# A change to a kernel

A Trainium2 kernel in raw Bass. Each change is traced through the code before it is run; then its result is given, and at the end why.

## The inputs

From the reference program:

~~~python
D_MODEL = 1024
BATCH = 1
SEQ = 256
DEPTH = 2
CHUNK = 64
PLE_DIM = 256
EPS = 1e-6
NEG_INF = -1e30
RET_HEADS = 4
RET_QK_DIM = 64
RET_V_DIM = 128
RET_ROPE_THETA = 10000.0
CA_HEADS = 8
CA_HEAD_DIM = 64
CA_BACK_CHUNKS = 8
CA_MAX_REL = 128
SW_Q_HEADS = 16
SW_KV_HEADS = 2
SW_HEAD_DIM = 64
SW_WINDOW = 128
SW_BACK_CHUNKS = SW_WINDOW // CHUNK - 1
ROPE_THETA = 500000.0
ROPE_DIM = SW_HEAD_DIM // 4
MOE_GROUPS = 4
MOE_EXPERTS_PER_GROUP = 4
MOE_TOP_K = 2
MOE_D_FF = 512
N_EVEN = (DEPTH + 1) // 2
N_ODD = DEPTH // 2
EVEN_IN_WIDTH = 2 * RET_HEADS * RET_QK_DIM + 2 * RET_HEADS * RET_V_DIM + 3 * CA_HEADS * CA_HEAD_DIM
EVEN_MIX_WIDTH = RET_HEADS * RET_V_DIM + CA_HEADS * CA_HEAD_DIM
ODD_IN_WIDTH = (SW_Q_HEADS + 2 * SW_KV_HEADS) * SW_HEAD_DIM
ODD_MIX_WIDTH = SW_Q_HEADS * SW_HEAD_DIM
kernel_name = "hybrid_streaming_retention_chunkattn_swa_hmoe"
~~~

The reference program's inputs, by name, type and shape:

~~~text
x: float32 [1, 256, 1024]
p: float32 [2, 1, 256, 256]
norm_mix: float32 [2, 1024]
norm_ffn: float32 [2, 1024]
norm_ple: float32 [2, 1024]
final_norm: float32 [1024]
even_w_in: float32 [1, 1024, 3072]
even_ret_gn: float32 [1, 512]
even_rel_bias: float32 [1, 8, 257]
even_w_out: float32 [1, 1024, 1024]
odd_w_qkv: float32 [1, 1024, 1280]
odd_b_qkv: float32 [1, 1280]
odd_sinks: float32 [1, 16]
odd_w_out: float32 [1, 1024, 1024]
odd_b_out: float32 [1, 1024]
moe_w_group: float32 [2, 1024, 4]
moe_b_group: float32 [2, 4]
moe_w_router: float32 [2, 1024, 4, 4]
moe_b_router: float32 [2, 4, 4]
moe_w_gate: float32 [2, 4, 4, 1024, 512]
moe_w_up: float32 [2, 4, 4, 1024, 512]
moe_w_down: float32 [2, 4, 4, 512, 1024]
ple_w_proj: float32 [2, 256, 1024]
ple_w_gate: float32 [2, 1024, 1024]
~~~

## The kernel

This version passes the check below. Parts that the changes do not touch are left out, as marked.

~~~python
from contextlib import ExitStack
import numpy as np
import concourse.bass as bass
from concourse import mybir
F32 = mybir.dt.float32
F32R = mybir.dt.float32r
I32 = mybir.dt.int32
ALU = mybir.AluOpType
ACT = mybir.ActivationFunctionType
AX = mybir.AxisListType
P = 128
D = 1024
KD = D // P
SEQ = 256
TT = SEQ // P
EPS = 1e-6
NEG = -1e30
CHUNK = 64
# ... lines 19 to 25 left out
G, E = 4, 4
NE = G * E
# ... lines 28 to 31 left out
SLOTS = 2 * SEQ
LAST = SLOTS - BLK
# ... lines 34 to 38 left out
U_GATE0, U_HALVES0, U_QKV, U_OUT1 = 60, 62, 63, 65
# ... lines 40 to 47 left out
def place_units():
    slot, before, landed, second = {}, {}, {}, {}
    last, firsts, seconds = {}, [0] * NSLOT, [0] * NSLOT
    def place(n, s):
        slot[n], before[n] = s, last.get(s)
        last[s] = n
        firsts[s] += 32 if n in (U_OUT1, U_OUT1 + 1) else 16
# ... lines 55 to 62 left out
    for u0, after, slots in ((U_MOE0, U_GATE0, BETWEEN_SLOTS), (U_MOE1, U_GATE1, END_SLOTS)):
        for q, n in enumerate(n for n in expert_units(u0) if n not in OUTSIDE):
            place(n, MOE_SLOTS[q % NSLOT])
        for n, s in enumerate(slots):
            place(after + n, s)
# ... lines 68 to 75 stand in the diff
    c[:, C_ID:C_ID + P] = np.eye(P)
    c[:, C_LOW:C_LOW + P] = i[:, None] < i[None, :]
    c[:, C_ONE:C_ONE + P] = 1.0
    first = i < CHUNK
    c[:, C_M0:C_M0 + P] = np.where(first[:, None] & ~first[None, :], NEG, 0.0)
    c[:, C_LESS:C_LESS + 16] = (np.arange(4)[None, :] < np.arange(4)[:, None]).reshape(16)
    def rotary(dim, theta):
        half = dim // 2
        inv = np.float32(theta) ** (-np.arange(half, dtype=np.float32) / np.float32(half))
        ang = (np.arange(SEQ, dtype=np.float32)[:, None] * inv[None, :]).astype(np.float32)
        co, si = np.cos(ang), np.sin(ang)
        tile = lambda a: a.reshape(TT, P, dim).transpose(1, 0, 2).reshape(P, TT * dim)
        return tile(np.concatenate([co, co], 1)), tile(np.concatenate([-si, si], 1))
    c[:, C_COSR:C_COSR + 128], c[:, C_SINR:C_SINR + 128] = rotary(64, 10000.0)
# ... lines 90 to 95 stand in the diff
        g = 1.0 - 2.0 ** (-5.0 - h)
        seen = (q // CHUNK)[None, :] >= (i // CHUNK)[:, None]
        dec[:, n] = np.where(seen, g ** np.abs(q[None, :] - i[:, None]), 0.0) * HD ** -0.5
    return c, dec.reshape(P, RH * SEQ).astype(np.float32)
# ... lines 100 to 125 left out
def build(nc, x, p, norm_mix, norm_ffn, norm_ple, final_norm, even_w_in, even_ret_gn, even_rel_bias, even_w_out,
# ... lines 127 to 131 left out
    with ExitStack() as ctx:
        def sb(name, shape, dt=F32):
            return ctx.enter_context(nc.sbuf_tensor(name, shape, dt))
        named = {}
        def sem(name):
            if name not in named:
                named[name] = ctx.enter_context(nc.semaphore(name))
            return named[name]
        W = sb("weights", [P, NSLOT, UN])
        H = sb("residual", [P, TT, D])
        XB = sb("normalised", [P, 2 * TT * D])
# ... lines 143 to 149 stand in the diff
        NSK = sb("minus_sinks", [P, SH])[:, :]
        HALF = sb("minus_half", [P, 8])
        RT = sb("router_temps", [P, 480])
        TBL = sb("block_table", [1, 17 + 2 * MAXOV], I32)
# ... lines 154 to 157 left out
        SROW = sb("token_slots", [P, 2, SEQ])[:, :, :]
        WROW = sb("token_gates", [P, 2, SEQ])[:, :, :]
        YS = sb("expert_outputs", [P, 2, FF], F32R)
        ACTO = sb("hidden_turned_odd", [P, KF, BLK])[:, :, :]
        ACTT = (sb("hidden_turned", [P, KF, BLK])[:, :, :], ACTO)
        SPREAD = sb("spread_gates", [P, 2 * SEQ])[:, :]
        PTMP = SPREAD[:, 0:SEQ]
        PT2 = sb("scatter_onehots", [P, 2, SEQ], F32R)
        TH, US = (sb(name, [P, 256])[:, :] for name in ("gate_tanh", "hidden"))
        AG = C[:, C_COSR:C_COSR + 256]
        PHT = sb("gather_onehots", [P, TT, SLOTS], F32R)
        with nc.sbuf_tensor("ple_weights_first", [P, D], F32) as WP0:
            pass
        XE = sb("expert_rows", [P, 2, KD, BLK])
        XO = XE[:, 0, :, :]
        XD = sb("weights_rest", [P, 2 * D])
        WP1 = XD[:, D:2 * D]
# ... lines 175 to 180 stand in the diff
        B = [ctx.enter_context(nc.psum_tensor(f"bank{n}", [P, 512], F32)) for n in range(8)]
        XT = XB[:, TT * D:2 * TT * D].rearrange("p (k s) -> p k s", k=KD)
        ident = C[:, C_ID:C_ID + P]
        def ar(a, b):
            return AR[:, a:b]
        SCR = W[:, 6:8, :].rearrange("p n u -> p (n u)")
        AQT = ar(0, 1024).rearrange("p (c s) -> p c s", c=4)
        AKT = ar(1024, 2048).rearrange("p (c s) -> p c s", c=4)
        AV = ar(2048, 3072).rearrange("p (t n) -> p t n", t=TT)
        RT4 = ar(3072, 4096).rearrange("p (c s) -> p c s", c=4)
        RVV = ar(4096, 5120).rearrange("p (t n) -> p t n", t=TT)
        GATE = ar(5120, 6144).rearrange("p (t n) -> p t n", t=TT)
# ... lines 193 to 195 left out
        STG = [XB[:, n * 1024:(n + 1) * 1024].rearrange("p (t n) -> p t n", t=TT) for n in range(2)]
# ... lines 197 to 206 left out
        BNS = RT[:, 0:48].rearrange("p (t h n) -> p t h n", t=TT, h=RH)
        BNA = RT[:, 48:64].rearrange("p (t h n) -> p t h n", t=TT, h=RH)
        BNE = RT[:, 64:72]
        BNR = RT[:, 72:80]
        HR0 = RT[:, 180:182]
        QR0 = RT[:, 182:184]
        RSTD_ROW = RT[:, 184:440]
        Q1 = ar(5120, 7168).rearrange("p (t n) -> p t n", t=TT)
        Q1T = ar(0, 2048).rearrange("p (c s) -> p c s", c=8)
        KV = ar(2048, 2560).rearrange("p (t n) -> p t n", t=TT)
        KDUP = ar(2560, 3072).rearrange("p (t g r n) -> p t g r n", t=TT, g=SKV, r=2)
        RB1 = ar(3072, 3648).rearrange("p (t h n) -> p t h n", t=TT, h=SH + SKV)
        VM = ar(3648, 3776)
        BQ = ar(3840, 5120)
        BO = ar(3840, 4864)
        K1T = ar(7168, 7680).rearrange("p (g s) -> p g s", g=SKV)
        K1M = ar(7680, 7936).rearrange("p (g s) -> p g s", g=SKV)
        SC1 = [XB[:, 512 * n:512 * n + 512] for n in range(2)]
        PT1 = [ar(5120 + 512 * n, 5632 + 512 * n) for n in range(2)]
        JUNK = XB[:, 1024:2048]
# ... lines 227 to 232 stand in the diff
        PINT = ar(6656, 7168).rearrange("p (k s) -> p k s", k=2)
        PIN = ar(6144, 6656).rearrange("p (t n) -> p t n", t=TT)
        WPL = (WP0[:, :], WP1)
        SIDE = ((XB[:, 0:512], XB[:, 512:1024]), (ar(6144, 6656), XB[:, 3584:4096]))
        THG = ar(0, 2048).rearrange("p (t n) -> p t n", t=TT)
        FW = ar(4096, 5120)
# ... lines 239 to 244 stand in the diff
            return bank[:, :].rearrange("p (k s) -> p k s", k=4)
        def h_done(event, t):
            return 4 * event + 2 * t + 2
        def unit(n):
            return W[:, SLOT[n], :]
        def used(n):
# ... lines 251 to 262 left out
            if n < U_OUT1:
                return "qkv_ready", 5 + n - U_QKV
            return "out1_ready", 3 + n - U_OUT1
# ... lines 266 to 278 left out
        def _(sp):
# ... lines 280 to 288 left out
            def cols(n, w, a, width=512):
# ... lines 290 to 299 left out
            def load(srcs, e, m, dst, done):
                s = srcs[m][e]
                if m < 2:
                    sp.dma_start(dst, s.rearrange("(p k) f -> p (k f)", p=P)).then_inc(done, 16)
                else:
                    sp.dma_start(dst.rearrange("p (j n) -> p j n", j=2), s.rearrange("(j p c) d -> p j (c d)", j=2, c=2))\
                        .then_inc(done, 16)
            def experts(l, u0):
                srcs = (wg_d, wu_d, wd_d)
                def load_half(e, m, n, half, done):
# ... lines 310 to 314 left out
                    sp.dma_start(dst, src).then_inc(done, 16)
                def half_reusable(n, half):
                    m = BEFORE[n]
                    before = [(l0, *divmod(m - u, 3)) for l0, u in ((0, U_MOE0), (1, U_MOE1))
# ... lines 319 to 322 left out
                    else:
                        l0, e0, m0 = before[0]
                        done = ("y_halves", "y_ready") if m0 == 2 else ("gate_up_halves", "gate_up_ready")
                        sp.wait_ge(sem(done[half]), NE * l0 + e0 + 1)
# ... lines 327 to 338 left out
                for e in range(NE):
                    if e == 3:
# ... lines 341 to 343 left out
                        sp.dma_start(side_product[l, :, 0, :], XB[:, 0:D]).then_inc(sem("side_first_stored"), 16)
# ... lines 345 to 391 left out
            for quarter in range(4):
                if quarter == 2:
                    sp.dma_start(H[:, 1, :], x[0, P:SEQ, :]).then_inc(sem("x1_landed"), 16)
# ... lines 395 to 397 left out
            sp.dma_start(C[:, P:], const[:, P:]).then_inc(sem("const_landed"), 16)
# ... lines 399 to 416 left out
            paired_rows(U_OUT1, odd_w_out[0], 0)
            paired_rows(U_OUT1 + 1, odd_w_out[0], 512)
# ... lines 419 to 421 left out
            sp.dma_start(out[0, tok(0), :], OUTB[:, 0, :]).then_inc(sem("stored"), 16)
            sp.wait_ge(sem("out_ready"), 2)
            sp.dma_start(out[0, tok(1), 512:D], OUTB[:, 1, 512:D]).then_inc(sem("stored"), 16)
            sp.wait_ge(sem("stored"), 48)
        @block.gpsimd
        def _(pool):
# ... lines 428 to 430 left out
            def power(kn):
                for t in range(TT):
                    pool.wait_ge(sem("ms_ready"), 2 * kn + t + 1)
                    pool.tensor_tensor(rstd(kn, t), ST[:, kn, 2 + t:3 + t], HALF[:, 0:1], ALU.pow)\
# ... lines 435 to 446 left out
            for l in range(2):
                pool.dma_start(WR[:, l, :, 0:4], moe_w_group[l].rearrange("(p k) g -> p k g", p=P)).then_inc(small, 16)
                pool.dma_start(WR[:, l, :, 4:20],
                               moe_w_router[l].rearrange("(p k) g e -> p k (g e)", p=P)).then_inc(small, 16)
                pool.dma_start(BR[:, l, 0:4], bcast(moe_b_group[l:l + 1, :])).then_inc(small, 16)
                pool.dma_start(BR[:, l, 4:20], bcast(moe_b_router[l:l + 1].rearrange("l g e -> l (g e)")))\
                    .then_inc(small, 16)
            pool.dma_start(SK[:, :], bcast(odd_sinks)).then_inc(small, 16)
            pool.wait_ge(sem("bias_moved"), 16)
            pool.dma_start(BIAS, toeplitz(skewed)).then_inc(sem("bias_moved"), 16)
            def side_rows(l):
# ... lines 458 to 464 stand in the diff
                          allow_small_or_imprecise_dtypes=True).then_inc(sem("iota_ready"), 1)
                pool.wait_ge(sem("moe_ready"), 2 * (l + 1))
                if l == 0:
# ... lines 468 to 485 left out
        def _(pe):
            def transposes(kn, t, banks):
# ... lines 488 to 491 left out
                for half in range(2):
                    for kk in range(4):
                        mm = pe.transpose(B[banks[half]][:, tok(kk)], H[:, t, 4 * half + kk:D:KD], ident)
                    mm.then_inc(sem("hT_ready"), 1)
# ... lines 496 to 513 stand in the diff
                for k in range(2 * quarter, 2 * quarter + 2):
                    mm = pe.matmul(B[0][:, :], XT[:, k, tok(0)], w[:, k, :], start=(k == 0), stop=(k == KD - 1))
                return mm
            def in_unit(u, t):
# ... lines 518 to 522 left out
            def turned_unit(u, pair):
# ... lines 524 to 527 left out
                w = unit(U_IN + u).rearrange("p (k n) -> p k n", k=KD)
                for c in range(2):
                    for k in range(KD):
                        mm = pe.matmul(B[2 * (u % 2) + pair][:, c * SEQ:(c + 1) * SEQ], w[:, k, tok(2 * pair + c)],
                                       XT[:, k, :], start=(k == 0), stop=(k == KD - 1))
                mm.then_inc(sem("in_ready"), 1)
            def rstd_row():
                for t in range(TT):
                    mm = pe.matmul(B[4][:, tok(t)], rstd(0, t).to_broadcast([P, P]), ident, start=True, stop=True)
                mm.then_inc(sem("rqk_turned"), 1)
            def turn(src, banks, name):
                for c in range(4):
                    for t in range(TT):
                        mm = pe.transpose(B[banks[c // 2]][:, (c % 2) * SEQ + t * P:(c % 2) * SEQ + (t + 1) * P],
# ... lines 542 to 544 left out
            def turn_rows(src, t, bank, name):
                for c in range(4):
                    mm = pe.transpose(B[bank][:, tok(c)], src[:, t, c * P:(c + 1) * P], ident)
# ... lines 548 to 669 left out
            project_rows(U_OUT0 + 1, 0, 1, "out0_ready")
            mixed0(1)
            def experts(l, u0):
                kn, out, done = 3 * l + 1, (U_OUT0, U_OUT1)[l], f"out{l}_ready"
# ... lines 674 to 682 stand in the diff
                        for t in range(TT):
                            mm = pe.transpose(B[1][:, k * SEQ + t * P:k * SEQ + (t + 1) * P], PIN[:, t, k * P:(k + 1) * P], ident)
                    mm.then_inc(sem("pT_ready"), 1)
                def side_part(t, half, k):
                    mm = pe.matmul(B[4 + 2 * t + half][:, :], PINT[:, k, tok(t)], WPL[k][:, half * 512:(half + 1) * 512],
                                   start=(k == 0), stop=(k == 1))
                    if k == 1:
                        mm.then_inc(sem("side_ready"), 1)
                if l == 0:
                    project_rows(out, 1, 2, done)
# ... lines 693 to 722 stand in the diff
                def gathered(group, t):
                    if group == 0:
                        pe.wait_ge(sem("onehots_ready"), 2 * l + t + 1)
                    if group == 0 or t == 1:
                        pe.wait_ge(sem("hs_low"), 3 * l + 1 + t * (group + 1))
                    for k in range(4 * group, 4 * group + 4):
                        if group == 1 and t == 0:
                            pe.wait_ge(sem("side_copied"), 4 * l + k - 3)
                        for part in range(2):
                            mm = pe.matmul(B[k][:, :], HSP[part][:, t, k:D:KD], PH[:, t, :], start=(t + part == 0),
# ... lines 733 to 735 left out
                def spread():
# ... lines 737 to 739 left out
                    for c in range(4):
                        pe.matmul(B[6][:, tok(c)], RT[:, 404 + c:405 + c].to_broadcast([P, P]), ident, start=True, stop=True)
                    for c in range(4):
                        mm = pe.matmul(B[7][:, tok(c)], RT[:, 86 + c:87 + c].to_broadcast([P, P]), ident, start=True, stop=True)
                    mm.then_inc(sem("srow_ready"), 1)
                def gate_up(bank, rows, slots, second, halves, parts=(0, 1)):
                    for k in range(4 * parts[0], 4 * parts[-1] + 4):
                        if k == KD // 2:
                            second()
                        for j in range(2):
                            a = k * FF + j * (FF // 2)
                            mm = pe.matmul(bank[j * BLK:(j + 1) * BLK, :].rearrange("p (m f) -> p m f", m=2), rows[:, k, :],
                                           W[:, slots, a:a + FF // 2], start=(k == 0), stop=(k == KD - 1))
                        if k == KD // 2 - 1 and halves is not None:
# ... lines 754 to 861 left out
                    n = u0 + 3 * e
                    pe.wait_ge(sem("xe_ready"), NE * l + e + 1)
                    gate_up(B[gu_bank(e)], XE[:, e], pair(n), lambda: wait_second(n, n + 1), None, (1,))\
                        .then_inc(sem("gate_up_ready"), 1)
# ... lines 866 to 873 stand in the diff
                first_rows(0)
                gathered(1, 1)
                first_rows(1)
                other_rows(0)
# ... lines 878 to 883 left out
                with pe.If(novf > 0):
                    pe.wait_ge(sem("ys_low_ready"), NE * (l + 1))
                    pe.drain().then_inc(ov_sem(l, "used"), 1)
                    with pe.Fori(0, novf) as b:
                        pe.wait_ge(ov_sem(l, "landed"), b * 48 + 48)
                        ov_wait(pe, l, b, "rows")
                        gate_up(B[4], XO, slice(0, 2), lambda: None, None).then_inc(ov_sem(l, "products"), 1)
# ... lines 891 to 903 left out
            def ple(l, gate, halves):
                kn = 3 * l + 2
                def gate_part(n, t, half):
                    pe.wait_ge(sem("xT_by_act" if half else "xT_by_dve"), 2 * kn + t + 1)
                    project_part(gate + n, t, gate_bank(t, n), half, "pg_ready")
# ... lines 909 to 1034 left out
        def _(act):
# ... lines 1036 to 1043 left out
            def xt_evac(kn, t, bank):
                act.wait_ge(sem("hT_ready"), 2 * (2 * kn + t) + 2)
                for kk in range(4):
                    i = act.activation(XT[:, 4 + kk, tok(t)], B[bank][:, tok(kk)], ACT.Copy, scale=NW[:, kn, 4 + kk:5 + kk])
                i.then_inc(sem("xT_by_act"), 1)
# ... lines 1049 to 1062 left out
            def in_evac(u):
                act.wait_ge(sem("rstd_ready"), 2)
                act.wait_ge(sem("in_ready"), 2 * u + 2)
                act.activation(dst[u][:, 1, :], B[2 * (u % 2) + 1][:, :], ACT.Copy, scale=rstd(0, 1)).then_inc(sem("in_by_act"), 1)
# ... lines 1067 to 1086 left out
            def mix_evac0(t):
                act.wait_ge(sem("pv0_ready"), 2 + 4 * t)
                copy(XT[:, 4:8, tok(t)], quad(B[7])).then_inc(sem("mix0T_by_act"), 1)
# ... lines 1090 to 1112 left out
            def experts(l, u0):
                kn = 3 * l + 1
                for t in range(TT):
                    squares(kn, t)
                    xt_evac(kn, t, 5 + 2 * t)
                    act.wait_ge(sem(f"out{l}_ready"), 3)
                    act.wait_ge(sem("rstd_ready"), 2 * kn + t + 1)
                    act.activation(HSP[0][:, t, :], H[:, t, :], ACT.Copy, scale=rstd(kn, t)).then_inc(sem("hs_high"), 1)
# ... lines 1121 to 1127 left out
                def rows(e, off=None, part=slice(0, KD), done="xe_ready"):
# ... lines 1129 to 1132 left out
                    copy(XE[:, e % 2, part], XS[:, part, bass.ds(off, BLK)]).then_inc(sem(done), 1)
# ... lines 1134 to 1143 left out
                for half in range(2):
# ... lines 1145 to 1150 left out
                    if half == 0:
                        act.wait_ge(sem("g_below_max"), l + 1)
                        act.activation(RT[:, 20:28], RT[:, 20:28], ACT.Exp).then_inc(sem("g_exp"), 1)
                        act.wait_ge(sem("second_below_first"), l + 1)
                        act.activation(RT[:, 84:86], RT[:, 84:86], ACT.Exp).then_inc(sem("second_exp"), 1)
# ... lines 1156 to 1193 left out
            def gate_tanh(l, t, half):
                act.wait_ge(sem("rstd_ready"), 2 * (3 * l + 2) + t + 1)
                act.wait_ge(sem("pg_ready"), 4 * l + 2 * t + half + 1)
                act.activation(THG[:, t, half * 512:(half + 1) * 512], B[gate_bank(t, half)][:, :], ACT.Tanh,
                               scale=rstd(3 * l + 2, t)).then_inc(sem("pg_tanh"), 1)
# ... lines 1199 to 1209 left out
            def q_evac(t, bank):
                act.wait_ge(sem("q1_turned"), 2 * t + 2)
                copy(Q1T[:, 4:8, tok(t)], quad(B[bank])).then_inc(sem("q1T_by_act"), 1)
# ... lines 1213 to 1228 left out
            def mix_evac(t):
                act.wait_ge(sem("pv1_ready"), 4 * t + 4)
                copy(XT[:, 1:KD:2, tok(t)], quad(B[1 + 6 * t])).then_inc(sem("mix1T_by_act"), 1)
# ... lines 1232 to 1269 left out
            act.activation(OUTB[:, 1, 0:512], OUTB[:, 1, 0:512], ACT.Copy, scale=rstd(6, 1)).then_inc(sem("out_by_act"), 1)
            act.wait_ge(sem("out_by_act"), 1)
            act.dma_start(out[0, tok(1), 0:512], OUTB[:, 1, 0:512]).then_inc(sem("stored"), 16)
        @block.vector
        def _(dve):
            steps = [0]
            def then(ins):
                steps[0] += 1
                ins.then_inc(sem("dve_steps"), 1)
                dve.wait_ge(sem("dve_steps"), steps[0])
            def mean_square(kn, t):
                times = 4.0 if kn in (2, 5) else 1.0
                dve.wait_ge(sem("squares_ready"), 2 * kn + t + 1)
                dve.tensor_scalar(ST[:, kn, 2 + t:3 + t], ST[:, kn, t:t + 1], times / D, times * EPS, ALU.mult, ALU.add)\
                    .then_inc(sem("ms_ready"), 1)
            def xt_evac(kn, t, bank):
                dve.wait_ge(sem("hT_ready"), 2 * (2 * kn + t) + 1)
                dve.tensor_tensor(XT[:, 0:4, tok(t)], quad(B[bank]), NW[:, kn, 0:4].unsqueeze(2).to_broadcast([P, 4, P]),
                                  ALU.mult).then_inc(sem("xT_by_dve"), 1)
            def add_rows(t, half, bank):
                hh = H[:, t, half * 512:(half + 1) * 512]
                dve.tensor_tensor(hh, hh, B[bank][:, :], ALU.add).then_inc(sem("h_updates"), 1)
# ... lines 1292 to 1295 left out
            dve.tensor_scalar(ident, PT0[0][:, 0:P], 0.0, None, ALU.is_equal).then_inc(sem("start_set"), 1)
            dve.wait_ge(sem("first_norm_landed"), 16)
            for t in range(TT):
                xt_evac(0, t, 4 + 2 * t)
                if t == 0:
                    dve.wait_ge(sem("rel_moved"), 16)
                    dve.tensor_copy(REL[:, 384 + 127:384 + REL_W], REL[:, 256:0:-1]).then_inc(sem("start_set"), 1)
                    dve.tensor_copy(REL[:, 384:384 + 127], REL[:, 256:257].to_broadcast([CH, 127])).then_inc(sem("start_set"), 1)
                mean_square(0, t)
            dve.wait_ge(sem("const_landed"), 16)
# ... lines 1306 to 1311 stand in the diff
                dve.wait_ge(sem("in_ready"), 7 + pair)
                dve.wait_ge(sem("rqk_turned"), 3)
                dve.tensor_tensor(AKT[:, 2 * pair:2 * pair + 2, :], B[2 + pair][:, :].rearrange("p (c s) -> p c s", c=2),
                                  RSTD_ROW[:, :].unsqueeze(1).to_broadcast([P, 2, SEQ]), ALU.mult)\
                    .then_inc(sem("in_by_dve"), 1)
            def in_evac(u):
                dve.wait_ge(sem("in_ready"), 2 * u + 1)
                dve.tensor_scalar(dst[u][:, 0, :], B[2 * (u % 2)][:, :], rstd(0, 0), None, ALU.mult).then_inc(sem("in_by_dve"), 1)
            def scale0(g):
# ... lines 1321 to 1331 left out
                dve.tensor_reduce(SM[:, t, h0:h0 + 2 * nh - 1:2], sc, AX.X, ALU.max, negate=True)\
                    .then_inc(sem("max0_ready"), 1)
            def normalise0(g):
# ... lines 1335 to 1341 left out
                dve.tensor_tensor(sc, sc, sums.unsqueeze(2).to_broadcast([P, nh, 512 // nh]), ALU.mult)\
                    .then_inc(sem("p0_scaled"), 1)
            def rotate(t):
                cosr = C[:, C_COSR + 64 * t:C_COSR + 64 * t + 64].unsqueeze(1).to_broadcast([P, 8, 64])
                sinr = C[:, C_SINR + 64 * t:C_SINR + 64 * t + 64]
# ... lines 1347 to 1350 left out
                dve.tensor_tensor(tmp[:, :, 0:32], raw[:, :, 32:64], sinr[:, 0:32].unsqueeze(1).to_broadcast([P, 8, 32]),
                                  ALU.mult)
                then(dve.tensor_tensor(tmp[:, :, 32:64], raw[:, :, 0:32],
                                       sinr[:, 32:64].unsqueeze(1).to_broadcast([P, 8, 32]), ALU.mult))
# ... lines 1355 to 1403 left out
            for t in range(TT):
                for h in range(RH):
                    c = slice(h * RV, (h + 1) * RV)
                    i = dve.tensor_scalar(RET[:, t, c], B[6 + t][:, c], BNA[:, t, h, 0:1], BNR[:, 4 * t + h:4 * t + h + 1],
                                          ALU.subtract, ALU.mult)
# ... lines 1409 to 1412 left out
            then(dve.tensor_tensor(BIAS[:, :, 128:256], BIAS[:, :, 128:256],
                                   C[:, C_M0:C_M0 + P].unsqueeze(1).to_broadcast([P, CH, P]), ALU.add))
# ... lines 1415 to 1431 left out
            def experts(l, u0):
                kn = 3 * l + 1
                def rows_low(t, a=0, b=KD):
                    cols = lambda ap: ap.rearrange("p (m k) -> p m k", k=KD)[:, :, a:b]
                    dve.wait_ge(sem("hs_high"), 2 * l + t + 1)
# ... lines 1437 to 1510 stand in the diff
                def rows_evac(k):
                    dve.wait_ge(sem("rows_ready"), 8 * l + k + 1)
                    dve.tensor_scalar(XS[:, k, :], B[k][:, :], NW[:, kn, k:k + 1], None, ALU.mult).then_inc(sem("rows_by_dve"), 1)
# ... lines 1514 to 1516 left out
                then(dve.tensor_reduce(GX, LG, AX.X, ALU.max))
                dve.tensor_tensor(GB, LG, wide(GX, 4), ALU.subtract).then_inc(sem("g_below_max"), 1)
                then(dve.tensor_tensor(SLT, O1, LE, ALU.mult))
                then(dve.tensor_reduce(M1, SLT, AX.X, ALU.add))
                then(dve.tensor_tensor(SLT, O2, LE, ALU.mult))
                then(dve.tensor_reduce(M2, SLT, AX.X, ALU.add))
                dve.tensor_tensor(SEC, M2, M1, ALU.subtract).then_inc(sem("second_below_first"), 1)
                dve.wait_ge(sem("g_exp"), l + 1)
                then(dve.tensor_reduce(GS, GB, AX.X, ALU.add))
# ... lines 1526 to 1531 left out
                def row_slots(oc, start, first, end, valid, tmp):
                    then(dve.tensor_scalar(oc, start, C[:, C_PM:C_PM + 1], None, ALU.add))
                    dve.tensor_tensor(valid, oc, first, ALU.is_ge)
                    then(dve.tensor_tensor(tmp, oc, end, ALU.is_lt))
                    then(dve.tensor_tensor(valid, valid, tmp, ALU.mult))
                    then(dve.scalar_tensor_tensor(out=oc, in0=oc, scalar=1.0, in1=valid, op0=ALU.add, op1=ALU.mult))
                    then(dve.tensor_scalar(oc, oc, 1.0, None, ALU.subtract))
                row_slots(OC, OFW, OFF, CI, MK, MK2)
                def hidden_turned(par, done):
                    dve.tensor_copy(ACTT[par].rearrange("p f s -> p (f s)"), B[6][:, 0:KF * BLK]).then_inc(done, 1)
                def stepped(ins, done):
                    if done is None:
                        then(ins)
                    else:
                        ins.then_inc(done[0], 1)
                        dve.wait_ge(done[0], done[1])
                def slot_gates(par, col, spread=None, gates=None):
                    stepped(dve.scalar_tensor_tensor(out=SPREAD, in0=SROW.rearrange("p c s -> p (c s)"), scalar=col,
                                                     in1=WROW.rearrange("p c s -> p (c s)"), op0=ALU.is_equal, op1=ALU.mult),
                            spread)
                    stepped(dve.tensor_reduce(GATES[:, par:par + 1], SPREAD, AX.X, ALU.add), gates)
                def onehots(par, col, done, first=None):
                    stepped(dve.tensor_scalar(PTMP, SROW[:, 0, :], col, None, ALU.is_equal), first)
                    dve.scalar_tensor_tensor(out=PT2[:, par, :], in0=SROW[:, 1, :], scalar=col, in1=PTMP,
                                             op0=ALU.is_equal, op1=ALU.add).then_inc(done, 1)
                def hidden_rows(par, gu, done):
                    dve.scalar_tensor_tensor(out=US, in0=AG, scalar=GATES[:, par:par + 1], in1=gu[:, 256:512],
                                             op0=ALU.mult, op1=ALU.mult).then_inc(done, 1)
                def low_part(bank, par, done):
                    dve.tensor_tensor(PHT[:, par, :], bank[:, :], YS[:, par, :].bitcast(F32), ALU.subtract).then_inc(done, 1)
# ... lines 1562 to 1591 left out
                        slot_gates((e + 1) % 2, OC[:, e + 1:e + 2])
                for e in range(6):
                    step(e)
                blocks = IOTA16[:, 0:MAXOV].unsqueeze(2).to_broadcast([P, MAXOV, NE])
# ... lines 1596 to 1601 stand in the diff
                                                  op0=ALU.is_gt, op1=ALU.add))
                then(dve.tensor_tensor_scan(NI, ones, NBK, 0.0, ALU.mult, ALU.add))
                then(dve.tensor_tensor(NBK, NI, NBK, ALU.subtract))
                then(dve.tensor_tensor(valid, blocks, wide_e(NBK), ALU.is_ge))
                then(dve.tensor_tensor(grid, blocks, wide_e(NI), ALU.is_lt))
                then(dve.tensor_tensor(valid, valid, grid, ALU.mult))
                then(dve.tensor_tensor(grid, valid, experts, ALU.mult))
                then(dve.tensor_reduce(OVE, grid, AX.X, ALU.add))
                then(dve.tensor_tensor(grid, valid, wide_e(CI), ALU.mult))
                then(dve.tensor_reduce(OVR, grid, AX.X, ALU.add))
                then(dve.tensor_tensor(grid, blocks, wide_e(NBK), ALU.subtract))
                then(dve.scalar_tensor_tensor(out=grid, in0=grid, scalar=float(BLK), in1=wide_e(OFF),
                                              op0=ALU.mult, op1=ALU.add))
                then(dve.tensor_tensor(grid, grid, valid, ALU.mult))
                then(dve.tensor_reduce(OVO, grid, AX.X, ALU.add))
                then(dve.tensor_scalar(OVO, OVO, float(BLK), None, ALU.add))
                then(dve.tensor_scalar(OVW, OVO, float(LAST), None, ALU.min))
                dve.tensor_copy(TBL[0:1, 16:17], NI[one, NE - 1:NE])
                dve.tensor_copy(TBL[0:1, 17:17 + MAXOV], OVW[one])
                dve.tensor_copy(TBL[0:1, 17 + MAXOV:17 + 2 * MAXOV], OVE[one]).then_inc(sem("table_ready"), 1)
# ... lines 1622 to 1676 left out
            def qkv_add(t, m):
                bank, width = ((4, 5, 0), (6, 7, 1))[t][m], (512, 512, 256)[m]
# ... lines 1679 to 1702 left out
            def turned_q(t, bank):
                dve.wait_ge(sem("q1_turned"), 2 * t + 1)
                dve.tensor_copy(Q1T[:, 0:4, tok(t)], quad(B[bank])).then_inc(sem("q1T_by_dve"), 1)
            def turned_k(t, bank):
# ... lines 1707 to 1710 left out
                dve.tensor_copy(K1T[:, :, tok(t)], kt).then_inc(sem("k1T_copied"), 1)
# ... lines 1712 to 1736 left out
            def mix_evac(t):
                dve.wait_ge(sem("pv1_ready"), 4 * t + 3)
                dve.tensor_copy(XT[:, 0:KD:2, tok(t)], quad(B[6 * t])).then_inc(sem("mix1T_by_dve"), 1)
# ... lines 1740 to 1817 left out
            dve.tensor_scalar(OUTB[:, 1, 512:768], OUTB[:, 1, 512:768], rstd(6, 1), None, ALU.mult).then_inc(sem("out_ready"), 1)
# ... lines 1819 to 1837 left out
~~~

## The check

Each version is built for the chip and then run in the instruction-level simulator with its race detector on. The run must end, and the outputs must be finite and agree with the reference within bounds. A version can fail by a data race, a semaphore race, a deadlock, NaN or inf, wrong values, a read of memory that it has not written, or a refusal by the build. The simulator fills memory that was never written with NaN and refuses most reads of bytes that still belong to an earlier tile.

## Change 1, to the kernel above

~~~diff
--- before.py
+++ after.py
@@ -68,8 +68,8 @@
     return slot, before, landed, second
 SLOT, BEFORE, LANDED, SECOND = place_units()
 C_ID, C_LOW, C_ONE, C_M0, C_LESS = 0, 128, 256, 384, 512
-C_COSR, C_SINR, C_COSO, C_SINO, C_REV, C_PM = 528, 656, 784, 816, 848, 852
-C_N = 853
+C_COSR, C_SINR, C_COSO, C_SINO, C_REV, C_PM, C_SEL = 528, 656, 784, 816, 848, 852, 853
+C_N = 873
 def constants():
     c = np.zeros((P, C_N), np.float32)
     i = np.arange(P)
@@ -90,6 +90,7 @@
     c[:, C_COSO:C_COSO + 32], c[:, C_SINO:C_SINO + 32] = rotary(ROT, 500000.0)
     c[:, C_REV:C_REV + 4] = [4, 3, 2, 1]
     c[:, C_PM] = i % BLK
+    c[:, C_SEL:C_SEL + 20] = (i % 32)[:, None] == np.arange(20)[None, :]
     dec = np.zeros((P, RH, SEQ), np.float64)
     q = np.arange(SEQ)
     for n, h in enumerate((0, 2, 1, 3)):
@@ -143,7 +144,8 @@
         C = sb("constants", [P, C_N])
         NW = sb("norm_weights", [P, 6, KD])
         GN = sb("ret_gn", [P, 4])
-        WR = sb("router_weights", [P, 2, KD, 20])
+        WRP = sb("router_weights", [P, 2 * KD * 20 + 12])
+        WR = WRP[:, 0:2 * KD * 20].rearrange("p (l k n) -> p l k n", l=2, k=KD)
         BR = sb("router_bias", [P, 2, 20])
         SK = sb("sinks", [P, SH])
         ST = sb("norm_stats", [P, 7, 6])
@@ -175,6 +177,9 @@
         GATES = sb("slot_gates", [P, 2])
         ZERO = sb("zero_column", [P, 1], F32R)
         IOTA16 = RT[:, 0:NE]
+        LSB = RT[:, 184:184 + SEQ]
+        CI, OFF = RT[:, 364:380], RT[:, 380:396]
+        SUMS0, SUMS1 = RT[:, 244:292], RT[:, 292:308]
         LASTSQ, FIRSTSQ = RT[:, 0:1], RT[:, 1:2]
         SM = RT[:, 80:144].rearrange("p (n h) -> p n h", n=4)
         ES = RT[:, 144:176].rearrange("p (t h) -> p t h", t=TT)
@@ -227,6 +232,7 @@
         XS = XB[:, 0:KD * SLOTS].rearrange("p (k s) -> p k s", k=KD)
         IOTA = XB[:, 2048:2048 + SLOTS]
         TMP = XB[:, 2560:3584].rearrange("p (t s) -> p t s", t=TT)
+        COMPARED = [ar(4096 + 160 * t, 4256 + 160 * t).rearrange("p (n i j) -> p n i j", n=G + 1, i=E) for t in range(TT)]
         PH = PHT[:, :, :]
         HSP = [HL[:, part] for part in range(2)]
         GRID = [SPREAD[:, n * 128:(n + 1) * 128] for n in range(2)]
@@ -239,6 +245,8 @@
         OUTB = ar(5120, 7168).rearrange("p (t n) -> p t n", t=TT)
         def rstd(kn, t):
             return ST[:, kn, 4 + t:5 + t]
+        def chosen(t):
+            return RT[:, 101 + 17 * t:117 + 17 * t]
         def tok(t):
             return slice(t * P, (t + 1) * P)
         def quad(bank):
@@ -458,7 +466,7 @@
                 pool.wait_ge(*((sem("ret_turned"), 2), (sem("q1_turned"), 4))[l])
                 pool.dma_start(PIN, p[l, 0].rearrange("(t p) d -> p t d", p=P)).then_inc(sem("p_landed"), 16)
             def experts(l):
-                pool.wait_ge(sem("logits_ready"), l + 1)
+                pool.wait_ge(sem("logit_parts"), 2 * l + 2)
                 pool.iota(IOTA, [[1, SLOTS]], base=0, channel_multiplier=0,
                           allow_small_or_imprecise_dtypes=True).then_inc(sem("iota_ready"), 1)
                 pool.iota(IOTA16, [[1, NE]], base=0, channel_multiplier=0,
@@ -496,18 +504,19 @@
             def xt_ready(kn, t):
                 pe.wait_ge(sem("xT_by_dve"), 2 * kn + t + 1)
                 pe.wait_ge(sem("xT_by_act"), 2 * kn + t + 1)
-            def project_part(n, t, bank, half, done, width=512, first=0):
-                if half == 0:
+            def project_part(n, t, bank, half, done, steps=(0, 4), width=512, first=0):
+                if half == 0 and steps[0] == 0:
                     s, v = landed(n)
                     pe.wait_ge(s, v)
                 w = unit(n)[:, first:first + KD * width].rearrange("p (k n) -> p k n", k=KD)
-                for k in range(half, KD, 2) if n in (U_OUT1, U_OUT1 + 1) else range(4 * half, 4 * half + 4):
+                ks = range(half, KD, 2) if n in (U_OUT1, U_OUT1 + 1) else range(4 * half, 4 * half + 4)
+                for k in ks[steps[0]:steps[1]]:
                     mm = pe.matmul(B[bank][:, 0:width], XT[:, k, tok(t)], w[:, k, :], start=(k == 0), stop=(k == KD - 1))
-                if half == 1:
+                if half == 1 and steps[1] == 4:
                     mm.then_inc(sem(done), 1)
             def project_rows(n, t, bank, done, width=512, first=0):
                 for half in range(2):
-                    project_part(n, t, bank, half, done, width, first)
+                    project_part(n, t, bank, half, done, (0, 4), width, first)
             def first_quarter(quarter):
                 pe.wait_ge(first_unit_landed(quarter), 16)
                 w = unit(U_IN).rearrange("p (k n) -> p k n", k=KD)
@@ -674,9 +683,14 @@
                 def logits(t, half):
                     pe.wait_ge(sem("xT_by_act" if half else "xT_by_dve"), 2 * kn + t + 1)
                     for k in range(4 * half, 4 * half + 4):
-                        mm = pe.matmul(B[0][:, t * 20:(t + 1) * 20], XT[:, k, tok(t)], WR[:, l, k, :],
-                                       start=(k == 0), stop=(k == KD - 1))
-                    return mm
+                        a, q = 20 * (KD * l + k), slice(32 * (k % 4), 32 * (k % 4) + 32)
+                        mm = pe.matmul(B[0][q, tok(t)], WRP[:, a:a + 32], XT[:, k, tok(t)], start=(half == 0), stop=(half == 1))
+                    if half == 1:
+                        mm.then_inc(sem("logit_parts"), 1)
+                def whole_logits(t):
+                    pe.wait_ge(sem("logits_moved"), 2 * l + t + 1)
+                    pe.matmul(B[0][:, SEQ + 20 * t:SEQ + 20 * t + 20], LSB[:, tok(t)], C[:, C_SEL:C_SEL + 20],
+                              start=True, stop=True).then_inc(sem("logits_ready"), 1)
                 def side_turned():
                     pe.wait_ge(sem("p_landed"), 16 * (l + 1))
                     for k in range(2):
@@ -693,30 +707,37 @@
                 transposes(kn, 0, (4, 5))
                 if l == 0:
                     project_part(out + 1, 1, 3, 0, done)
-                side_turned()
-                if l == 0:
                     pe.wait_ge(sem("small_landed"), 15 * 16)
+                    pe.wait_ge(sem("start_set"), 7)
+                else:
+                    side_turned()
                 logits(0, 0)
                 logits(0, 1)
-                project_part(out + 1, 1, 3, 1, done)
+                if l == 0:
+                    side_turned()
+                project_part(out + 1, 1, 3, 1, done, (0, 2))
+                whole_logits(0)
+                project_part(out + 1, 1, 3, 1, done, (2, 4))
                 pe.wait_ge(sem("pT_copied"), l + 1)
                 pe.wait_ge(sem("side_weights_landed"), 32 * (l + 1))
                 side_part(0, 0, 0)
                 transposes(kn, 1, (6, 7))
                 side_part(0, 0, 1)
                 logits(1, 0)
-                logits(1, 1).then_inc(sem("logits_ready"), 1)
+                logits(1, 1)
                 side_part(0, 1, 0)
+                whole_logits(1)
+                low, one = C[:, C_LOW:C_LOW + P], C[:, C_ONE:C_ONE + P]
+                pe.wait_ge(sem("chosen"), 3 * l + 1)
+                pe.matmul(B[1][:, 0:3 * NE], one, SUMS0, start=True, stop=False)
+                pe.matmul(B[1][:, 0:NE], low, chosen(0), start=False, stop=False)
                 side_part(0, 1, 1)
                 side_part(1, 0, 0)
-                pe.wait_ge(sem("chosen"), l + 1)
-                M = RT[:, 100:132].rearrange("p (t e) -> p t e", t=TT)
-                low, one = C[:, C_LOW:C_LOW + P], C[:, C_ONE:C_ONE + P]
-                pe.matmul(B[2][:, 0:NE], one, M[:, 0, :], start=True, stop=False)
-                pe.matmul(B[2][:, 0:NE], one, M[:, 1, :], start=False, stop=True).then_inc(sem("counts_ready"), 1)
-                pe.matmul(B[1][:, 0:NE], low, M[:, 0, :], start=True, stop=True)
-                pe.matmul(B[1][:, NE:2 * NE], one, M[:, 0, :], start=True, stop=False)
-                pe.matmul(B[1][:, NE:2 * NE], low, M[:, 1, :], start=False, stop=True).then_inc(sem("ranks_ready"), 1)
+                pe.wait_ge(sem("chosen"), 3 * l + 2)
+                pe.matmul(B[1][:, NE:2 * NE], low, chosen(1), start=False, stop=False)
+                pe.wait_ge(sem("chosen"), 3 * l + 3)
+                pe.matmul(B[1][:, 0:3 * NE].rearrange("p (n e) -> p n e", n=3), one,
+                          SUMS1.unsqueeze(1).to_broadcast([P, 3, NE]), start=False, stop=True).then_inc(sem("ranks_ready"), 1)
                 side_part(1, 0, 1)
                 side_part(1, 1, 0)
                 side_part(1, 1, 1)
@@ -866,8 +887,6 @@
                 gathered(0, 0)
                 gathered(0, 1)
                 gathered(1, 0)
-                if l == 0:
-                    pe.wait_ge(sem("start_set"), 6)
                 pe.wait_ge(sem("rows_by_act"), 4 * l + 2)
                 pe.wait_ge(sem("rows_by_dve"), 4 * l + 2)
                 open_sums(0)
@@ -1306,6 +1325,7 @@
             dve.wait_ge(sem("rstd_ready"), 2)
             dve.tensor_scalar(QR0, ST[:, 0, 4:6], HD ** -0.5, None, ALU.mult)
             dve.tensor_scalar(HR0, ST[:, 0, 4:6], 0.5, None, ALU.mult).then_inc(sem("start_set"), 1)
+            dve.memset(WRP[:, 2 * KD * 20:], 0.0).then_inc(sem("start_set"), 1)
             dve.tensor_scalar(ZERO[:, :], C[:, C_ONE:C_ONE + 1], 0.0, None, ALU.mult).then_inc(sem("start_set"), 1)
             dst = {0: STG[0], 1: RVV, 4: AV}
             def keys_evac(pair):
@@ -1437,74 +1457,90 @@
                     dve.scalar_tensor_tensor(out=cols(HSP[1][:, t, :]), in0=cols(H[:, t, :]), scalar=rstd(kn, t),
                                              in1=cols(HSP[0][:, t, :].bitcast(F32)), op0=ALU.mult, op1=ALU.subtract)\
                         .then_inc(sem("hs_low"), 1)
-                for t in range(TT):
-                    for half in range(2):
-                        if l == 0 or t == 1:
-                            dve.wait_ge(sem(f"out{l}_ready"), 2 * t + half + 1)
-                            add_rows(t, half, 2 * t + half)
-                    mean_square(kn, t)
-                    xt_evac(kn, t, 4 + 2 * t)
-                    rows_low(t, 0, KD if t == 0 else 4)
+                def logits_moved(t):
+                    dve.wait_ge(sem("logit_parts"), 2 * l + t + 1)
+                    dve.tensor_copy(LSB[:, tok(t)], B[0][:, tok(t)]).then_inc(sem("logits_moved"), 1)
+                def add_out(t, half):
+                    dve.wait_ge(sem(f"out{l}_ready"), 2 * t + half + 1)
+                    add_rows(t, half, 2 * t + half)
                 t3 = lambda a, n: RT[:, a:a + 2 * n].rearrange("p (t n) -> p t n", t=TT)
                 wide = lambda ap, n: ap.to_broadcast([P, TT, n])
                 LGE = t3(140, 20)
                 LG, LE = LGE[:, :, 0:4], LGE[:, :, 4:20]
                 GB, GX, GS, GOH = t3(20, 4), t3(36, 1), t3(38, 1), t3(40, 4)
                 M1, M2, SEC, W1, W2, GWT = t3(56, 1), t3(90, 1), t3(84, 1), t3(86, 1), t3(88, 1), t3(92, 1)
-                M = t3(100, NE)
-                O1, O2, ORD, SLT = t3(180, NE), t3(212, NE), t3(244, NE), t3(276, NE)
-                SLT2 = t3(148 + 300, NE)
-                ABOVE, SAME = XB[:, 2560:2720], XB[:, 2720:2880]
-                CNT, NBK, CI, NI, OFF = (RT[:, 308 + 16 * n:324 + 16 * n] for n in range(5))
+                O1, O2, SLT = t3(180, NE), t3(212, NE), t3(276, NE)
+                CNT, NBK, NI = (RT[:, 308 + 16 * n:324 + 16 * n] for n in range(3))
                 S1, S2 = t3(404, 1), t3(406, 1)
                 OC, OFW = RT[:, 408:424], RT[:, 424:440]
                 OVE, OVR, OVO, OVW, OC2 = (RT[:, 440 + 8 * n:448 + 8 * n] for n in range(5))
                 MK, MK2 = RT[:, 180:196], RT[:, 196:212]
-                dve.wait_ge(sem("logits_ready"), l + 1)
-                for t in range(TT):
+                ones = C[:, C_ONE:C_ONE + NE]
+                less = C[:, C_LESS:C_LESS + 16].rearrange("p (i j) -> p i j", i=E).unsqueeze(1).to_broadcast([P, G + 1, E, E])
+                def ranked(t):
+                    dve.wait_ge(sem("logits_ready"), 2 * l + t + 1)
                     dve.wait_ge(sem("rstd_ready"), 2 * kn + t + 1)
-                    i = dve.scalar_tensor_tensor(out=LGE[:, t, :], in0=B[0][:, t * 20:(t + 1) * 20], scalar=rstd(kn, t),
-                                                 in1=BR[:, l, :], op0=ALU.mult, op1=ALU.add)
-                then(i)
-                four = lambda a: a.rearrange("p (n i j) -> p n i j", i=E, j=E)
-                le = LGE.rearrange("p t (g e) -> p t g e", e=E)
-                for t in range(TT):
-                    one, other = le[:, t].unsqueeze(3).to_broadcast([P, G + 1, E, E]), le[:, t].unsqueeze(2).to_broadcast([P, G + 1, E, E])
-                    dve.tensor_tensor(four(ABOVE)[:, 5 * t:5 * t + 5], other, one, ALU.is_gt)
-                    i = dve.tensor_tensor(four(SAME)[:, 5 * t:5 * t + 5], other, one, ALU.is_equal)
-                then(i)
-                less = C[:, C_LESS:C_LESS + 16].unsqueeze(1).to_broadcast([P, TT * (G + 1), 16])
-                then(dve.tensor_tensor(SAME.rearrange("p (n m) -> p n m", m=16), SAME.rearrange("p (n m) -> p n m", m=16),
-                                       less, ALU.mult))
-                then(dve.tensor_tensor(ABOVE, ABOVE, SAME, ALU.add))
-                then(dve.tensor_reduce(RT[:, 324:364], ABOVE.rearrange("p (n j) -> p n j", j=E), AX.X, ALU.add))
-                rank = RT[:, 324:364].rearrange("p (t g e) -> p t g e", t=TT, g=G + 1)
-                then(dve.tensor_scalar(GOH, rank[:, :, 0, :], 0.0, None, ALU.is_equal))
-                in_group = GOH.unsqueeze(3).to_broadcast([P, TT, G, E])
-                def picked(a, limit, op):
-                    return dve.scalar_tensor_tensor(out=RT[:, a:a + 32].rearrange("p (t g e) -> p t g e", t=TT, g=G),
-                                                    in0=rank[:, :, 1:, :], scalar=limit, in1=in_group, op0=op, op1=ALU.mult)
-                picked(100, 2.0, ALU.is_lt).then_inc(sem("chosen"), 1)
-                picked(180, 0.0, ALU.is_equal)
-                then(picked(212, 1.0, ALU.is_equal))
-                dve.wait_ge(sem("counts_ready"), l + 1)
-                then(dve.tensor_copy(CNT, B[2][:, 0:NE]))
-                ones = C[:, C_ONE:C_ONE + NE]
-                then(dve.tensor_tensor_scan(CI, ones, CNT, 0.0, ALU.mult, ALU.add))
-                then(dve.tensor_tensor(OFF, CI, CNT, ALU.subtract))
+                    then(dve.scalar_tensor_tensor(out=LGE[:, t, :], in0=B[0][:, SEQ + 20 * t:SEQ + 20 * t + 20], scalar=rstd(kn, t),
+                                                  in1=BR[:, l, :], op0=ALU.mult, op1=ALU.add))
+                    le = LGE[:, t].rearrange("p (g e) -> p g e", e=E)
+                    this, other = le.unsqueeze(3).to_broadcast([P, G + 1, E, E]), le.unsqueeze(2).to_broadcast([P, G + 1, E, E])
+                    above, same = COMPARED[t][:, :, :, 0:E], COMPARED[t][:, :, :, E:2 * E]
+                    then(dve.tensor_tensor(same, other, this, ALU.is_equal))
+                    dve.tensor_tensor(above, other, this, ALU.is_gt)
+                    then(dve.tensor_tensor(same, same, less, ALU.mult))
+                    rank = RT[:, 324 + 20 * t:344 + 20 * t]
+                    then(dve.tensor_reduce(rank, COMPARED[t].rearrange("p n i j -> p (n i) j"), AX.X, ALU.add))
+                    rank = rank.rearrange("p (g e) -> p g e", g=G + 1)
+                    then(dve.tensor_scalar(GOH[:, t], rank[:, 0, :], 0.0, None, ALU.is_equal))
+                    in_group = GOH[:, t].unsqueeze(2).to_broadcast([P, G, E])
+                    def picked(out, limit, op):
+                        return dve.scalar_tensor_tensor(out=out.rearrange("p (g e) -> p g e", g=G), in0=rank[:, 1:, :], scalar=limit,
+                                                        in1=in_group, op0=op, op1=ALU.mult)
+                    before = SUMS0[:, 0:NE] if t == 0 else SUMS1
+                    i = picked(chosen(t), 2.0, ALU.is_lt)
+                    if t == 0:
+                        then(i)
+                        then(dve.tensor_tensor_scan(before, ones, RT[:, 100:116], 0.0, ALU.mult, ALU.add))
+                        dve.tensor_copy(SUMS0[:, 2 * NE:3 * NE], before)
+                        dve.tensor_tensor(SUMS0[:, NE:2 * NE], before, chosen(0), ALU.add).then_inc(sem("chosen"), 1)
+                    else:
+                        i.then_inc(sem("chosen"), 1)
+                        dve.wait_ge(sem("chosen"), 3 * l + 2)
+                        dve.tensor_tensor_scan(before, ones, RT[:, 117:133], 0.0, ALU.mult, ALU.add).then_inc(sem("chosen"), 1)
+                    picked(O1[:, t], 0.0, ALU.is_equal)
+                    i = picked(O2[:, t], 1.0, ALU.is_equal)
+                    if t == 1:
+                        then(i)
+                dve.memset(RT[:, 100:118:17], 0.0)
+                if l == 0:
+                    add_out(0, 0)
+                    add_out(0, 1)
+                mean_square(kn, 0)
+                xt_evac(kn, 0, 4)
+                rows_low(0)
+                logits_moved(0)
+                add_out(1, 0)
+                ranked(0)
+                add_out(1, 1)
+                mean_square(kn, 1)
+                xt_evac(kn, 1, 6)
+                logits_moved(1)
+                rows_low(1, 0, 4)
+                ranked(1)
                 dve.wait_ge(sem("ranks_ready"), l + 1)
-                then(dve.tensor_tensor(SLT, B[1][:, 0:32].rearrange("p (t e) -> p t e", t=TT),
-                                       OFF.unsqueeze(1).to_broadcast([P, TT, NE]), ALU.add))
-                dve.tensor_tensor(ORD, O1, SLT, ALU.mult)
-                then(dve.tensor_tensor(SLT2, O2, SLT, ALU.mult))
-                dve.tensor_reduce(S1, ORD, AX.X, ALU.add)
-                then(dve.tensor_reduce(S2, SLT2, AX.X, ALU.add))
+                slots = B[1][:, 0:2 * NE].rearrange("p (t e) -> p t e", t=TT).unsqueeze(1).to_broadcast([P, 2, TT, NE])
+                both = lambda a: RT[:, a:a + 64].rearrange("p (r t e) -> p r t e", r=2, t=TT)
+                dve.tensor_tensor(both(244), both(180), slots, ALU.mult)
+                then(dve.tensor_copy(OFF, B[1][:, 2 * NE:3 * NE]))
+                then(dve.tensor_reduce(RT[:, 404:408], RT[:, 244:308].rearrange("p (n e) -> p n e", n=4), AX.X, ALU.add))
                 dve.wait_ge(sem("iota_ready"), 2 * (l + 1))
                 for t in range(TT):
                     then(dve.tensor_scalar(TMP[:, t, :], IOTA, S2[:, t, :], None, ALU.is_equal))
                     dve.scalar_tensor_tensor(out=PH[:, t, :], in0=IOTA, scalar=S1[:, t, :], in1=TMP[:, t, :],
                                              op0=ALU.is_equal, op1=ALU.add).then_inc(sem("onehots_ready"), 1)
                 one = slice(0, 1)
+                dve.memset(CI[:, NE - 1:NE], float(SLOTS))
+                dve.tensor_copy(CI[:, 0:NE - 1], OFF[:, 1:NE])
                 then(dve.tensor_scalar(OFW, OFF, float(LAST), None, ALU.min))
                 dve.tensor_copy(TBL[0:1, 0:NE], OFW[one]).then_inc(sem("table_ready"), 1)
                 rows_low(1, 4, KD)
@@ -1596,6 +1632,7 @@
                 experts = IOTA16.unsqueeze(1).to_broadcast([P, MAXOV, NE])
                 valid, grid = (g.rearrange("p (b e) -> p b e", b=MAXOV) for g in GRID)
                 wide_e = lambda a: a.unsqueeze(1).to_broadcast([P, MAXOV, NE])
+                then(dve.tensor_tensor(CNT, CI, OFF, ALU.subtract))
                 then(dve.tensor_scalar(NBK, CNT, float(BLK), None, ALU.is_gt))
                 for n in range(2, SEQ // BLK):
                     then(dve.scalar_tensor_tensor(out=NBK, in0=CNT, scalar=float(n * BLK), in1=NBK,
~~~

### Trace

Step 1. Hunks in order.
- Constants: `C_SEL` at 853, `C_N` 853 to 873, filled with `(i % 32) == j`.
- `WRP` of 332 columns, `WR` a view of 0:320.
- New RT names: `LSB` 184:440, `CI` 364:380, `OFF` 380:396, `SUMS0` 244:292, `SUMS1` 292:308. `COMPARED` sits in AR 4096:4416. `chosen(t)` is RT 101:117 and 118:134.
- Pool waits `logit_parts` instead of `logits_ready`.
- `project_part` gains `steps`.
- PE: logits by quadrant, `whole_logits`, new order, ranks and counts in bank 1.
- The later `start_set` 6 wait goes; a wait for 7 comes earlier.
- DVE: pad memset, per-tile `ranked`, slots straight from bank 1, `CNT` recomputed late.

Step 2. Operand bounds. `a = 20 * (KD * l + k)` runs 0, 20, ..., 140 for l=0 and 160, ..., 300 for l=1. The last slice is 300:332, the full width. Its last 12 columns come from `dve.memset(WRP[:, 2 * KD * 20:], 0.0)`. At l=0, k=7, columns 140:172 spill into layer 1's weights; `small_landed` at 15*16 comes first, and that loop loads both layers. The memset needs a wait: with one increment inserted before ZERO's, the old 6 becomes 7, and `pe.wait_ge(sem("start_set"), 7)` precedes the first logits and, in PE order, `open_sums`. Any other waiter on ZERO's count would be in left-out lines.

Step 3. Quadrant accumulation. For t=0, k=0..3 start at partitions 0, 32, 64, 96 in columns 0:128 of bank 0; k=4..7 add to the same quadrants. Could one start clear another's bits? The Trainium skill gives the zero region as the bank times the quadrants written, so the four starts are independent. For t=1 the starts clear bits over tile 0's finished columns only, and data stays. Output starts 0/32/64/96 are legal column tiles, all in one row tile.

Step 4. The selection product. LSB row 32j+n holds the partial of output n from k=j and j+4. `LSB[:, tok(t)]` transposed times `C_SEL` sums four rows per n<20; rows 20..31 are finite and meet zeros. The result is 128 tokens by 20 columns at 256+20t. C_SEL arrives with the constant DMA; DVE waited `const_landed` long before its `logits_moved` increment, so PE is ordered after it.

Step 5. Bank 0 conflicts. Does `logits(1, 0)` write while `ranked(0)` reads columns 256:276? It waits `xT_by_dve` 2*kn+2, which DVE increments in `xt_evac(kn, 1, 6)`, after `ranked(0)` with its `then` waits. `logits_moved(t)` reads finish before `whole_logits(t)` through the semaphore. At l=0 `add_out(0, 0)` reads bank 0 ahead of `xt_evac(kn, 0, 4)`, which the first logits wait for. Later gathers wait `onehots_ready`. No overlap is left.

Step 6. Bank 1. `side_turned()` at l=0 now follows the logits, hence follows `add_out(0, 1)`. The rank sums start after PE passed `pT_copied`. One start over 0:48, then adds at 0:16, 16:32 and 0:48: all columns have their bits set, so all add. DVE reads only after `ranks_ready`.

Step 7. Deadlock trial. DVE: `xt_evac(kn,0)`, `rows_low(0)` (needs `hs_high`, ACT, which needs `out` 3, given by `project_rows(out, 1, 2)` at l=0), `logits_moved(0)`, `add_out(1,0)`, `ranked(0)`, `add_out(1,1)`. PE: logits 0, steps (0, 2) of half 1 of the projection, `whole_logits(0)`, steps (2, 4) giving `out` 4. `ranked(0)` needs only `whole_logits(0)`, which needs only `logits_moved(0)`. Then `transposes(kn, 1)` follows `add_out(1,1)`. `side_part` waits `pT_copied`, whose producer is in left-out lines; `side_turned` itself waits only on `p_landed`, so no cycle shows. At l=1 the first half of the projection is outside the printed part, as before.

Step 8. Projection split. For half 1 `ks` is 4..7, or 1,3,5,7 for U_OUT1; slices [0:2] and [2:4] cover it, the stop falls on 7, and one increment comes at `steps[1] == 4`. Printed callers pass five arguments or go through `project_rows`. A left-out caller giving width by position cannot be checked.

Step 9. RT overlaps. LSB tile 0 is 184:312, read by PE before `logits_ready` 2l+1; only then does DVE write O1, O2 and SUMS0 there. LSB tile 1 is 312:440: it covers rank 0 (324:344), already consumed, and none of SUMS0, SUMS1 or the chosen columns that PE still reads. Rank 1 (344:364), OFF, CI and S1/S2 come after `logits_ready` 2l+2. Products at 244:308 come after `ranks_ready`.

Step 10. Arithmetic. Columns 100 and 117 are zeroed by `RT[:, 100:118:17]`; the scan over 100:116 gives exclusive sums over experts. Column sums of SUMS0 and SUMS1 give total offsets; the middle third adds tile 0's counts. Slots of tile 0 are offset plus `low`, of tile 1 offset plus count 0 plus `low`. `CI` is OFF shifted with 512 at the end; `CI - OFF` restores the counts. The reduction to 404:408 gives S1 t0, t1, S2 t0, t1, as `spread` reads them. PSUM is one input only.

Step 11. `chosen` counts: 3l+1 after SUMS0, 3l+2 after chosen(1), 3l+3 after SUMS1, all from DVE. PE's three waits match. The early memset of 100 and 117 falls inside `SM`; the last ACT readers there sit in left-out lines, though softmax normalising on DVE follows those exponentials.

Step 12. Ranking. COMPARED rows hold 4 `above` and 4 `same*less`; reducing over 8 gives the same rank as before. Each use follows a `then`.

Step 13. AR 4096:4416. At l=0 RVV lived there; PE read it before the out projections, which `add_out` waited for. At l=1 BO covered it, and BQ and FW load over it. The waits on those loads are left out, so whether a load can overlap `ranked` is not visible.

Step 14. XB. Pool's iota overwrites XT k=0,1; `logit_parts` 2l+2 sits on the last logits matmul, and PE matmuls complete in order, so every XT read is finished.

Step 15. Weighing. No printed line leads to a fault. The riskiest new access is `COMPARED` in AR, closed for RVV by the `add_out` waits; the loads of BQ and FW remain unseen, and a race there would be the likeliest failure. Next comes some unseen waiter on a renumbered semaphore. The forecast is a pass.

Verdict before the run: it passes the check (chance of passing: 72 in 100).

### Result

The version passed the check. It also gave the right result on a Trainium2 chip.

## Why change 1 passed

A near version failed with a data race:

~~~text
PsumBankConflict: PSUM bank conflict (core 0): DVE READ(bank1) and the earlier PE WRITE(bank1) both use PSUM bank 1, partitions 0-31, and nothing orders them: the earlier instruction is PE instruction #342 and engine DVE is only synchronized with PE instructions through #336.
Prior Instruction I-1088 :  PE Matmult out=[dt.float32@bank1_set:[[512, 128], [1, 512]]] in=[dt.float32r@gather_onehots_set:[[1024, 128], [1, 512]], dt.float32r@rows_split_set+1:[[4096, 128], [8, 128]]] start_tensor_calc=True stop_tensor_calc=False tile_size=(128, 128) tile_position=(0, 0) 
[cut]
~~~

From that version to this one:

~~~diff
--- before.py
+++ after.py
@@ -179,4 +179,5 @@
         IOTA16 = RT[:, 0:NE]
         LSB = RT[:, 184:184 + SEQ]
+        CI, OFF = RT[:, 364:380], RT[:, 380:396]
         SUMS0, SUMS1 = RT[:, 244:292], RT[:, 292:308]
         LASTSQ, FIRSTSQ = RT[:, 0:1], RT[:, 1:2]
@@ -1470,5 +1471,5 @@
                 M1, M2, SEC, W1, W2, GWT = t3(56, 1), t3(90, 1), t3(84, 1), t3(86, 1), t3(88, 1), t3(92, 1)
                 O1, O2, SLT = t3(180, NE), t3(212, NE), t3(276, NE)
-                CNT, NBK, CI, NI, OFF = (RT[:, 308 + 16 * n:324 + 16 * n] for n in range(5))
+                CNT, NBK, NI = (RT[:, 308 + 16 * n:324 + 16 * n] for n in range(3))
                 S1, S2 = t3(404, 1), t3(406, 1)
                 OC, OFW = RT[:, 408:424], RT[:, 424:440]
@@ -1530,5 +1531,6 @@
                 slots = B[1][:, 0:2 * NE].rearrange("p (t e) -> p t e", t=TT).unsqueeze(1).to_broadcast([P, 2, TT, NE])
                 both = lambda a: RT[:, a:a + 64].rearrange("p (r t e) -> p r t e", r=2, t=TT)
-                then(dve.tensor_tensor(both(244), both(180), slots, ALU.mult))
+                dve.tensor_tensor(both(244), both(180), slots, ALU.mult)
+                then(dve.tensor_copy(OFF, B[1][:, 2 * NE:3 * NE]))
                 then(dve.tensor_reduce(RT[:, 404:408], RT[:, 244:308].rearrange("p (n e) -> p n e", n=4), AX.X, ALU.add))
                 dve.wait_ge(sem("iota_ready"), 2 * (l + 1))
@@ -1538,7 +1540,6 @@
                                              op0=ALU.is_equal, op1=ALU.add).then_inc(sem("onehots_ready"), 1)
                 one = slice(0, 1)
-                then(dve.tensor_copy(OFF, B[1][:, 2 * NE:3 * NE]))
-                dve.tensor_copy(CI[:, 0:NE - 1], B[1][:, 2 * NE + 1:3 * NE])
                 dve.memset(CI[:, NE - 1:NE], float(SLOTS))
+                dve.tensor_copy(CI[:, 0:NE - 1], OFF[:, 1:NE])
                 then(dve.tensor_scalar(OFW, OFF, float(LAST), None, ALU.min))
                 dve.tensor_copy(TBL[0:1, 0:NE], OFW[one]).then_inc(sem("table_ready"), 1)
~~~

The tightest place is the hand-over of bank 1. The rank sums leave slots in `B[1][:, 0:2 * NE]` and offsets in `B[1][:, 2 * NE:3 * NE]`, and the first gather group then writes `B[k]` for k = 0 to 3, bank 1 included. What releases it is `pe.wait_ge(sem("onehots_ready"), 2 * l + t + 1)`.

Here both DVE reads of the rank sums in bank 1, the `both(244)` product and `then(dve.tensor_copy(OFF, B[1][:, 2 * NE:3 * NE]))`, stand after the `ranks_ready` wait and before either one-hot increment. `CI` is later built from `OFF[:, 1:NE]`, which is SBUF.

The near version copied `OFF` and `CI` out of bank 1 after the one-hot loop. By then PE was released. The message's earlier instruction is PE #342, a bank 1 matmul on `gather_onehots` and `rows_split_set+1` with start True and stop False: `gathered(0, 0)`, k = 1, part 0. DVE was synchronised only through #336. The printed part of the message does not name the DVE instruction; likely it is the late `OFF` copy.

Deciding rule: a bank must be read out before the increment that lets PE rewrite it. The order comes from the code, the conflict from the message; the PSUM page lists TensorE write with VectorE read of one bank and quadrant as a collision. The near version on a chip: not run.

The trace in hindsight. Step 6 comes nearest: "DVE reads only after `ranks_ready`" closes the start of bank 1's life, not its end. Step 5 applies `onehots_ready` to bank 0 only; no step sets the `OFF` copy against it, and step 15 ranks `COMPARED` riskiest.

False, step 7: "`ranked(0)` needs only `whole_logits(0)`"; it also waits `rstd_ready` for 2*kn+1.

False, step 8: "Printed callers pass five arguments or go through `project_rows`"; the two calls with `(0, 2)` and `(2, 4)` pass six.

Steps 2, 7, 8, 11 and 13 left doubts on omitted lines: other `start_set` waiters, the `pT_copied` producer, other callers, `SM` readers, loads over AR. The pass settles them for the simulator's check, and the separate chip run gave the right result.

To carry over. When a change makes DVE consume a PSUM bank directly, list every read of that bank and check that each precedes the increment that releases the next TensorE write to it, as well as following the producer's semaphore.
